# A change to a kernel

A Trainium2 kernel in raw Bass. Each change is traced through the code before it is run; then its result is given, and at the end why.

## The inputs

From the reference program:

~~~python
D_MODEL = 1024
BATCH = 1
SEQ = 1024
DEPTH = 2
GRID_W = 64
HEAD_DIM = 64
N_HEADS_A = D_MODEL // (2 * HEAD_DIM)
N_HEADS_B = D_MODEL // (4 * HEAD_DIM)
N_GROUPS_C = D_MODEL // (4 * HEAD_DIM)
WIDTH_A = N_HEADS_A * HEAD_DIM
WIDTH_B = N_HEADS_B * HEAD_DIM
WIDTH_C = N_GROUPS_C * HEAD_DIM
MIX_WIDTH = WIDTH_A + WIDTH_B + WIDTH_C
N_HEADS_TOTAL = MIX_WIDTH // HEAD_DIM
IN_WIDTH = 3 * WIDTH_A + 2 * WIDTH_B + WIDTH_C
NA_ROWS_MAX = 8
NA_COLS = 16
CHUNK = 128
D_FF = -(-8 * D_MODEL // (3 * 256)) * 256
EPS = 1e-6
NEG_INF = -1e9
kernel_name = "hybrid_natten_gmlp_fnet_encoder"
_drawn_inputs = setup_inputs
def setup_inputs(seed: int = 0) -> dict:
    key = jax.random.key(seed)
    ks = jax.random.split(key, 16)
    f32 = jnp.float32
    nrm = lambda k, shp, sc: jax.random.normal(k, shp, f32) * sc
    return {
        "x": jax.random.normal(ks[0], (BATCH, SEQ, D_MODEL), f32),
        "norm_mix_g": 1.0 + nrm(ks[1], (DEPTH, D_MODEL), 0.05),
        "w_in": nrm(ks[2], (DEPTH, D_MODEL, IN_WIDTH), D_MODEL ** -0.5),
        "rpb": nrm(ks[3], (DEPTH, N_HEADS_A, 2 * NA_ROWS_MAX - 1, 2 * NA_COLS - 1), 0.5),
        "gmlp_ln_g": 1.0 + nrm(ks[4], (DEPTH, WIDTH_B), 0.05),
        "gmlp_ln_b": nrm(ks[5], (DEPTH, WIDTH_B), 0.02),
        "w_spatial": nrm(ks[6], (DEPTH, N_HEADS_B, CHUNK, CHUNK), CHUNK ** -0.5),
        "b_spatial": 1.0 + nrm(ks[7], (DEPTH, N_HEADS_B, CHUNK), 0.1),
        "head_norm_g": 1.0 + nrm(ks[8], (DEPTH, MIX_WIDTH), 0.05),
        "w_out": nrm(ks[9], (DEPTH, MIX_WIDTH, D_MODEL), MIX_WIDTH ** -0.5),
        "norm_ffn_g": 1.0 + nrm(ks[10], (DEPTH, D_MODEL), 0.05),
        "w_gate": nrm(ks[11], (DEPTH, D_MODEL, D_FF), D_MODEL ** -0.5),
        "w_up": nrm(ks[12], (DEPTH, D_MODEL, D_FF), D_MODEL ** -0.5),
        "w_down": nrm(ks[13], (DEPTH, D_FF, D_MODEL), D_FF ** -0.5),
        "final_norm_g": 1.0 + nrm(ks[14], (D_MODEL,), 0.05),
    }
def setup_inputs(seed=0):
    import zlib
    import numpy as np
    out = dict(_drawn_inputs(seed))
    spreads = {}
    factors = {'gmlp_ln_g': 3.389, 'gmlp_ln_b': 7.662}
    for name, (base, spread) in spreads.items():
        noise = np.random.default_rng([zlib.crc32(name.encode()), seed]).standard_normal(out[name].shape)
        drawn = base * np.exp(spread * noise) if base else spread * noise
        out[name] = __import__('jax').numpy.asarray(drawn.astype(out[name].dtype))
    for name, factor in factors.items():
        out[name] = (out[name] * factor).astype(out[name].dtype)
    return out
~~~

## The kernel

This version passes the check below. Parts that the changes do not touch are left out, as marked.

~~~python
from contextlib import ExitStack
import numpy as np
import concourse.bass as bass
from concourse import mybir
F32 = mybir.dt.float32
F32R = mybir.dt.float32r
F16 = mybir.dt.float16
ALU = mybir.AluOpType
ACT = mybir.ActivationFunctionType
AX_X = mybir.AxisListType.X
P = 128
D, S, DEPTH = 1024, 1024, 2
KT_D = D // P
HALF = 512
DH = 64
# ... lines 16 to 40 left out
OUT_P, OUT_M, PIECES = 18, 26, 34
# ... lines 42 to 51 left out
OUT_ORDER = [4, 5, 6, 7, 0, 1, 2, 3]
FFT_STEPS = 13
K_MAJOR = [(k, h) for k in range(KT_D) for h in range(2)]
LAST_FIRST = [(k, 1) for k in range(KT_D)] + [(k, 0) for k in range(KT_D)]
# ... lines 56 to 81 left out
X_ADDS = 44
def x_final(k, h):
    return (20, 28)[k >= 4] + k % 4 + 1 if h else (36, 40)[k >= 4] + k % 4 + 1
# ... lines 85 to 91 left out
AT = dict(
    X=0, HH=32, HL=64,
    QH=96, KH=112, QL=128, KL=32, RAW=64, SQ=120,
    TW=96, EO=112, Z=120, T=128, AB=128, SQB=128,
    VN=96, UV=144, XC=160, VB0=152, VB1=160,
    ACC=192, RM=196, BIAS0=176, BIAS1=188, L=168, OT=174,
# ... lines 98 to 107 left out
def build(nc, x, win, wout, wom, wg, wu, wd, bias, wsp, bsp, lng, lnb, gmix, ghead, gffn, gfin,
          tw, bd, ident, out):
    ctx = ExitStack()
    with ctx:
        def at(name, kb, shape, dt=F32):
            return nc.alloc_sbuf_tensor_at(name, shape, dt, offset=BASE + int(kb * KB))
        X = at("x_res", AT["X"], [P, KT_D, S])
        HH = at("h_hi", AT["HH"], [P, KT_D, S], F32R)
        HL = at("h_lo", AT["HL"], [P, KT_D, S], F32R)
# ... lines 117 to 126 left out
        MB, MC = UV[:, 0], XC[:, :, :]
        BIAS = [at(f"bias{n}", AT[f"BIAS{n}"], [P, HA, NKEY]) for n in range(2)]
        SQB = at("mix_sq", AT["SQB"], [P, 2, 8, WB])
        SQ = at("x_sq", AT["SQ"], [P, 4, HALF])
        ACC = at("x_sq_sum", AT["ACC"], [P, 2, HALF])
        RM = at("rstd_mix", AT["RM"], [P, 2, HALF])
# ... lines 133 to 138 left out
        L = at("logits", AT["L"], [P, 4, NKEY])
        OT = at("att_tok", AT["OT"], [P, HA, DH])
# ... lines 141 to 144 left out
        OUTS = at("out_t", AT["HH"], [P, KT_D, S])
# ... lines 146 to 172 left out
        ONES = keep("ones", [P, P])
# ... lines 174 to 179 left out
        RT = keep("rstd_tok", [P, 8])
# ... lines 181 to 187 left out
        GM = keep("g_mix", [P, KT_D])
        GH = keep("g_head", [P, KT_D])
        GF = keep("g_ffn", [P, KT_D])
        GO = keep("g_final", [P, KT_D])
# ... lines 192 to 201 left out
        B = [ctx.enter_context(nc.psum_tensor(f"bank{i}", [P, HALF], F32)) for i in range(8)]
        def sem(name):
            return ctx.enter_context(nc.semaphore(name))
        x_landed = {k: sem(f"x_landed{k}") for k in (0, 1, 2, 4, 6)}
        const_landed = sem("const_landed")
        layer_landed, gm_landed = sem("layer_landed"), sem("gm_landed")
        tw_landed, v_stored = sem("tw_landed"), sem("v_stored")
        bias_landed = [[sem(f"bias{n}_landed{x}") for x in range(2)] for n in range(2)]
        vb_landed = [sem("vb_landed0"), sem("vb_landed1")]
        w_landed = [sem(f"w_landed{s}") for s in range(SLOTS)]
        w_hi, w_ready, w_used = sem("w_hi"), sem("w_ready"), sem("w_used")
        memsets = sem("memsets")
        dve_passed = sem("dve_passed")
        x_hi_made, x_lo_made, x_squared, x_summed, x_ssq, x_rms, x_rstd = (
            sem(x) for x in ("x_hi_made", "x_lo_made", "x_squared", "x_summed", "x_ssq", "x_rms", "x_rstd"))
        acc_full = sem("acc_full")
        rt_var, rt_made = sem("rt_var"), sem("rt_made")
        xc_act, xc_dve, z_ev, v_act, v_dve = (
            sem(x) for x in ("xc_act", "xc_dve", "z_ev", "v_act", "v_dve"))
        q_raw, q_hi, q_lo, k_raw, k_hi, k_lo = (
            sem(x) for x in ("q_raw", "q_hi", "q_lo", "k_raw", "k_hi", "k_lo"))
        ln_stat, ln_var, ln_rstd, ln_step = sem("ln_stat"), sem("ln_var"), sem("ln_rstd"), sem("ln_step")
        sp_full, mb_made = sem("sp_full"), sem("mb_made")
        fft_step = sem("fft_step")
        dft_full, ab_act, ab_dve, cd_full, cd_done, mc_made = (
            sem("dft_full"), sem("ab_act"), sem("ab_dve"), sem("cd_full"), sem("cd_done"), sem("mc_made"))
        hs_sq, hs_red, hs_var, hs_rstd, hs_norm = (
            sem("hs_sq"), sem("hs_red"), sem("hs_var"), sem("hs_rstd"), sem("hs_norm"))
        bt_full, bt_hi, bt_lo = sem("bt_full"), sem("bt_hi"), sem("bt_lo")
        s_full, l_made, p_made, pt_full, pt_dve, pt_act, pv_done = (
            sem(x) for x in ("s_full", "l_made", "p_made", "pt_full", "pt_dve", "pt_act", "pv_done"))
        o_copied, o_turned = sem("o_copied"), sem("o_turned")
        o_eps, o_sq, o_red, o_var, o_rstd, o_norm = (
            sem(x) for x in ("o_eps", "o_sq", "o_red", "o_var", "o_rstd", "o_norm"))
        ot_full, raw_made, mix_hi, mix_lo = (sem(x) for x in ("ot_full", "raw_made", "mix_hi", "mix_lo"))
        out_full, out_added = sem("out_full"), sem("out_added")
        y_squared, y_summed, y_ssq, y_var, y_rstd, y_r = (
            sem(x) for x in ("y_squared", "y_summed", "y_ssq", "y_var", "y_rstd", "y_r"))
        op_raw, op_hi, op_lo = sem("op_raw"), sem("op_hi"), sem("op_lo")
        gu_landed = [[sem(f"w_{'gu'[mx]}{i}_landed") for i in range(2)] for mx in range(2)]
        s_sum, s_hi, s_lo, step_done = sem("s_sum"), sem("s_hi"), sem("s_lo"), sem("step_done")
        p1_copied, hid_made, silu_made = sem("p1_copied"), sem("hid_made"), sem("silu_made")
        hid_stored = {n: sem(f"{n}_stored") for n in OPERAND}
        t_landed = [sem(f"t_landed{i}") for i in range(T_RING)]
        t_hi, t_lo = sem("t_hi"), sem("t_lo")
        wd_landed = {n: sem(f"wd_{n}") for n in ("a11_0", "a11_1", "a11_2", "a21_0", "a21_1", "a12")}
        early_landed = {p: sem(f"early{p}_landed") for p in (1, 2)}
# ... lines 249 to 254 stand in the diff
        block = ctx.enter_context(nc.Block())
        def half(h):
            return slice(h * HALF, (h + 1) * HALF)
        def grid(ap):
            return ap.rearrange("p (r c) -> p r c", c=GW)
        def x_ready(e, l, k, h):
            if l:
                e.wait_ge(x_added, (l - 1) * X_ADDS + x_final(k, h))
            else:
                e.wait_ge(x_landed[k if k < 2 else k - k % 2], 16)
        def split_nth(l, p):
            return l * PIECES + SPLIT_ORDER.index(p) + 1
        def used_nth(l, p):
            return l * len(USED_ORDER) + USED_ORDER.index(p) + 1
        def made(l, p, name):
            return l * NI * PER_PAIR + EVENT_NTH[p, name] + 1
        def chosen(p, j, name):
            if p == 1 and name in ("ag", "au"):
                return name + "2"
            if p == 1 and j < 4 and name == "g11":
                return "x0"
# ... lines 276 to 306 left out
        def batch_out(t, b):
            k, q = 4 + b // 2, b % 2
            if b < 4:
                return t[:, k, half(q)]
# ... lines 311 to 319 left out
        def _(sp):
# ... lines 321 to 339 left out
            def load_out(l, p):
                s = ALL_SLOT[p]
                src = wout[l, OUT_ORDER[p - OUT_P]] if p < OUT_M else wom[l, p - OUT_M]
                sp.dma_start(WR[s][:, :], src).then_inc(w_landed[s], 16)
# ... lines 344 to 363 left out
            sp.wait_ge(x_landed[KT_D - 2], 16)
            load_constants(0)
            for l in range(DEPTH):
# ... lines 367 to 370 left out
                if not l:
                    for dst, src in ((GO, gfin), (IDENT, ident)):
                        sp.dma_start(dst[:, :], src).then_inc(const_landed, 16)
# ... lines 374 to 483 left out
                    store_hidden(l, p, "b22", "g22", "m22")
                    store_hidden(l, p, "t2", "x0", "t2")
                    store_hidden(l, p, "t3", "x1", "t3")
                    if p < 2:
                        sp.wait_ge(hid_stored["b11"], 16 * (l * NI + p + 2))
                        sp.dma_start(HID["g11"][:, :], hscr["b11"][p + 1]).then_inc(early_landed[p + 1], 16)
                    store_hidden(l, p, "b21", "g21", "m21")
                    store_hidden(l, p, "t4", "t4", "t4")
                    if p == 0:
                        sp.wait_ge(p1_stored, 32 * (l + 1))
                        for mx in range(2):
                            sp.dma_start(HID[("ag", "au")[mx]][:, :], pscr[mx]).then_inc(early_landed[2], 16)
                for r in range(5, DN_STEPS):
                    load_hidden(l, r)
                    if l + 1 < DEPTH:
                        if r == 20:
                            for n in OPERAND:
                                sp.wait_ge(hid_stored[n], 16 * (l + 1) * NI)
                            load_constants(l + 1)
                            load_piece(l + 1, 0)
                        if r == 66:
# ... lines 505 to 512 stand in the diff
            nc.gpsimd.memset(ONES[:, :], 1.0).then_inc(memsets, 1)
            nc.gpsimd.memset(NHALF[:, :], -0.5).then_inc(memsets, 1)
            nc.gpsimd.memset(EPS_T[:, :], EPS).then_inc(memsets, 1)
            pool.wait_ge(memsets, 3)
            def piece_lo(l, p):
                s = ALL_SLOT[p]
                pool.wait_ge(w_hi, split_nth(l, p))
                nc.gpsimd.tensor_tensor(WL[s][:, :], WR[s][:, :], WH[s][:, :], ALU.subtract).then_inc(w_ready, 1)
            def ffn_rstd(n):
                pool.wait_ge(y_var, n)
                nc.gpsimd.tensor_tensor(RTF[:, :], RTF[:, :], NHALF[:, 0:4], ALU.pow).then_inc(y_rstd, 1)
            pool.wait_ge(w_ready, 1)
            piece_lo(0, 1)
            for l in range(DEPTH):
                piece_lo(l, 2)
                pool.wait_ge(rt_var, l + 1)
                nc.gpsimd.tensor_tensor(RT[:, :], RT[:, :], NHALF[:, 0:8], ALU.pow).then_inc(rt_made, 1)
                for p in (3, 4, 5, 6, 7, 8):
                    piece_lo(l, p)
                pool.wait_ge(ln_var, l + 1)
                nc.gpsimd.tensor_tensor(LR[:, :], LR[:, :], NHALF[:, 0:8], ALU.pow).then_inc(ln_rstd, 1)
                for p in (14, 15, 9, 10, 12, 11):
                    piece_lo(l, p)
                for n in range(2):
                    pool.wait_ge(hs_var, l * 2 + n + 1)
                    nc.gpsimd.tensor_tensor(SR[:, :], SS[:, :], NHALF[:, :], ALU.pow).then_inc(hs_rstd, 1)
                    if n == 0:
                        piece_lo(l, 13)
                for p in (17, 16):
                    piece_lo(l, p)
                for t in range(8):
                    pool.wait_ge(o_var, l * 8 + t + 1)
                    nc.gpsimd.tensor_tensor(SR[:, 0:HA], SS[:, 0:HA], NHALF[:, 0:HA], ALU.pow).then_inc(o_rstd, 1)
                    if t in (2, 5, 6):
                        piece_lo(l, {2: 18, 5: 19, 6: 20}[t])
                for p in range(21, 30):
                    piece_lo(l, p)
                ffn_rstd(2 * l + 1)
                for p in range(30, PIECES):
                    piece_lo(l, p)
                ffn_rstd(2 * l + 2)
                if l + 1 < DEPTH:
                    piece_lo(l + 1, 0)
                    pool.wait_ge(t_lo, (l + 1) * DN_STEPS)
# ... lines 557 to 562 stand in the diff
                act.dma_start(X[:, k, :], x[k]).then_inc(x_landed[k], 16)
            for k in range(2, KT_D, 2):
                act.dma_start(X[:, k:k + 2, :], x[k:k + 2].rearrange("k p n -> p k n")).then_inc(x_landed[k], 16)
            act.wait_ge(memsets, 3)
            nc.scalar.activation(JUNK[:, :], EPS_T[:, :], ACT.Copy)
            def x_hi(l, k, h):
                x_ready(act, l, k, h)
                nc.scalar.activation(HH[:, k, half(h)], X[:, k, half(h)], ACT.Copy,
                                     scale=GM[:, k:k + 1]).then_inc(x_hi_made, 1)
            def x_square(l, i):
                order = X_ORDER[l]
                k, h = order[i]
                x_ready(act, l, k, h)
                if i >= 4:
                    act.wait_ge(x_summed, l * 14 + summed(order, i - 4))
                nc.scalar.activation(SQ[:, i % 4, :], X[:, k, half(h)], ACT.Square).then_inc(x_squared, 1)
            def rms(l):
                for h in range(2):
                    act.wait_ge(x_ssq, l * 3 + h + 1)
                    nc.scalar.activation(RM[:, h, :], B[4 + h][:, :], ACT.Sqrt, scale=1.0 / D,
                                         bias=EPS_T[:, :]).then_inc(x_rms, 1)
            def piece_hi(l, p):
                s = ALL_SLOT[p]
                act.wait_ge(w_landed[s], 16 * (l * PER_SLOT[s] + nth_in_slot(p) + 1))
                nc.scalar.activation(WH[s][:, :], WR[s][:, :], ACT.Copy).then_inc(w_hi, 1)
            def ring_hi(l, q):
# ... lines 589 to 616 left out
                nc.scalar.activation(SH[q % W_RING][:, :], weight_block(q), ACT.Copy).then_inc(s_hi, 1)
            def hidden_hi(l, r):
                t = r % T_RING
                act.wait_ge(t_landed[t], 16 * (l * NI + r // T_RING + 1))
                nc.scalar.activation(TH[t][:, :], TR[t][:, :], ACT.Copy).then_inc(t_hi, 1)
# ... lines 622 to 626 left out
            def load_down(l, block, p0, p1, landed):
                src = wd[l].rearrange("(i f) p n -> f p i n", f=2)[(0, 0, 1, 1)[block], :, p0:p1,
                                                                 (0, 512, 0, 512)[block]:(512, 1024, 512, 1024)[block]]
                act.dma_start(WD[:, block, p0:p1, :], src).then_inc(wd_landed[landed], 16)
# ... lines 631 to 644 left out
            def y_square(l, i):
# ... lines 646 to 650 left out
                nc.scalar.activation(SQF[i % 3][:, :], X[:, m, half(h)], ACT.Square).then_inc(y_squared, 1)
            def operand_hi(l, n, k):
# ... lines 653 to 658 left out
                src = {"b11": B11_RAW, "b21": B21_RAW, "t1": T1_RAW, "t2": T2_RAW, "b22": H22, "t3": T3_RAW,
                       "t4": T4_RAW}[name]
                nc.scalar.activation(OPH[name][:, k, :], src[:, k, :], ACT.Copy).then_inc(op_hi, 1)
# ... lines 662 to 668 left out
            for l in range(DEPTH):
# ... lines 670 to 677 left out
                for b in (0, 1, 4, 5):
                    act.wait_ge(acc_full, l * 40 + (b | 1) + 1)
                    nc.scalar.activation(XC[:, b, :], B[b // 2][:, (b % 2) * WB:(b % 2 + 1) * WB], ACT.Copy,
                                         scale=RT[:, b:b + 1]).then_inc(xc_act, 1)
                for p in (3, 4, 5, 6):
                    piece_hi(l, p)
                for n, b in enumerate(BANKS):
                    act.wait_ge(acc_full, l * 40 + 8 + n + 1)
                    nc.scalar.activation(UV[:, :, b, :], B[b][:, :].rearrange("p (u n) -> p u n", u=2),
                                         ACT.Gelu_apprx_tanh, scale=RT[:, b:b + 1]).then_inc(z_ev, 1)
                for b in range(4):
                    act.wait_ge(dft_full, l * 8 + b + 1)
                    nc.scalar.activation(AB[:, 0, 2 * b:2 * b + 2, :], B[4 + b][:, :], ACT.Copy).then_inc(ab_act, 1)
                for p in (7, 8, 14, 15, 9, 10):
                    piece_hi(l, p)
                for n, b in enumerate(BANKS):
                    if b % 2 == 0:
                        act.wait_ge(acc_full, l * 40 + 16 + n + 1)
                        nc.scalar.activation(VN[:, b, :], B[b][:, :], ACT.Copy,
                                             scale=RT[:, b:b + 1]).then_inc(v_act, 1)
                act.wait_ge(cd_full, l * 2 + 2)
                for b in range(4):
                    nc.scalar.activation(MC[:, 2 * b:2 * b + 2, :], B[b][:, :].rearrange("p (a n) -> p a n", a=2),
                                         ACT.Copy).then_inc(mc_made, 1)
# ... lines 702 to 710 left out
                for n, b in enumerate(BANKS):
                    act.wait_ge(q_raw, l * 8 + n + 1)
                    nc.scalar.activation(q_view(QH, b), q_view(QR_, b), ACT.Copy).then_inc(q_hi, 1)
                piece_hi(l, 16)
                nc.scalar.activation(JUNK[:, :], EPS_T[:, :], ACT.Exp)
                for b in range(8):
                    act.wait_ge(k_raw, l * 8 + b + 1)
                    nc.scalar.activation(KH_[:, b // 2, half(b % 2)], KR_[:, b // 2, half(b % 2)],
                                         ACT.Copy).then_inc(k_hi, 1)
                def mixed_hi(h):
                    act.wait_ge(s_full, l * 64 + 64)
                    act.wait_ge(raw_made, l * 8 + 7 + h)
                    for k in range(NP):
                        nc.scalar.activation(HH[:, k, half(h)], RAW[:, k, half(h)], ACT.Copy,
                                             scale=GH[:, k:k + 1]).then_inc(mix_hi, 1)
                def probs(t):
# ... lines 727 to 729 left out
                    nc.scalar.activation(L[:, t % 4, :], L[:, t % 4, :], ACT.Exp, scale=-1.0,
                                         bias=NM[:, t % 4:t % 4 + 1],
                                         accum_out=SUM[:, (t // 8) % 2, t % 8:t % 8 + 1]).then_inc(p_made, 1)
                for i in range(41):
                    if i < 32:
                        probs(2 * i)
                    if 1 <= i < 33:
# ... lines 737 to 740 left out
                        nc.scalar.activation(PT[:, t % 4, :], B[3][:, 0:NKEY], ACT.Copy).then_inc(pt_act, 1)
                    if i < 32:
                        probs(2 * i + 1)
                    if i < 8:
# ... lines 745 to 747 left out
                        nc.scalar.activation(batch_out(HH, b), batch_in(b), ACT.Copy,
                                             scale=GH[:, k:k + 1]).then_inc(bt_hi, 1)
# ... lines 750 to 754 left out
                    if i >= 12 and i % 4 == 0:
                        tile = (i - 12) // 4
                        act.wait_ge(ot_full, l * 8 + tile + 1)
                        nc.scalar.activation(raw_out(tile),
                                             B[6 + tile % 2][:, :].rearrange("p (k r c) -> p k r c", k=NP, c=QC),
                                             ACT.Copy).then_inc(raw_made, 1)
# ... lines 761 to 798 left out
                def gate_up(s):
                    p, j = ORDER[s - 1]
                    if j < 2:
# ... lines 802 to 804 left out
                        else:
                            act.wait_ge(y_ssq, 2 * l + 2)
                        if p == 2 and l:
                            act.wait_ge(hid_stored[("b22", "b21")[j]], 16 * l * NI)
                        nc.scalar.activation(HID[chosen(p, j, ("ag", "au")[j])][:, :], B[gate_up_bank(p, 1, j)][:, :],
                                             ACT.Copy).then_inc(p1_copied, 1)
# ... lines 811 to 823 left out
                            operand_hi(l, chunk, k)
                for r in range(DN_STEPS):
                    prepare_hi(l, GU_STEPS + r + LEAD)
                    if r == 2:
                        act.wait_ge(step_done, l * STEPS + GU_STEPS)
                        load_down(l, 2, 0, NI, "a12")
                    if r in (12, 13):
                        for j in (2 * (r - 12), 2 * (r - 12) + 1):
                            act.wait_ge(x_added, l * X_ADDS + j + 1)
                            nc.scalar.activation(UT[:, j, :], B[(0, 1, 2, 6)[j]][:, :], ACT.Copy).then_inc(u1_copied, 1)
                    i = r - 58
                    if l + 1 < DEPTH:
                        if r == 30:
                            piece_hi(l + 1, 0)
                            act.wait_ge(gm_landed, (l + 2) * 16)
                        if r == 70:
                            piece_hi(l + 1, 1)
                    if 0 <= i < 8 or 10 <= i < 14:
                        i -= 2 * (i >= 10)
                        if l + 1 < DEPTH:
                            x_hi(l + 1, *X_ORDER[l + 1][i])
# ... lines 845 to 850 stand in the diff
                for h in range(2):
                    dve.wait_ge(x_rms, l * 2 + h + 1)
                    nc.vector.reciprocal(RM[:, h, :], RM[:, h, :]).then_inc(x_rstd, 1)
            def x_lo(l, i):
                k, h = X_ORDER[l][i]
                dve.wait_ge(x_hi_made, l * 16 + i + 1)
                nc.vector.scalar_tensor_tensor(out=HL[:, k, half(h)], in0=X[:, k, half(h)], scalar=GM[:, k:k + 1],
                                               in1=HH[:, k, half(h)], op0=ALU.mult, op1=ALU.subtract)\
                    .then_inc(x_lo_made, 1)
            def x_sum(l, i):
                order = X_ORDER[l]
                h = order[i][1]
                first = [j for j, (_, hh) in enumerate(order) if hh == h][:2]
                if i == first[0]:
                    return
                dve.wait_ge(x_squared, l * 16 + i + 1)
                before = sum(order[j] != next(o for o in order if o[1] == order[j][1]) for j in range(i))
                if i == first[1]:
                    nc.vector.tensor_tensor(ACC[:, h, :], SQ[:, first[0] % 4, :], SQ[:, i % 4, :], ALU.add)\
                        .then_inc(x_summed, 1)
                else:
                    dve.wait_ge(x_summed, l * 14 + before)
                    nc.vector.tensor_tensor(ACC[:, h, :], ACC[:, h, :], SQ[:, i % 4, :], ALU.add)\
                        .then_inc(x_summed, 1)
            def final_variance(h):
                n = 2 * DEPTH + 2 - h
                dve.wait_ge(y_ssq, n)
                if not h:
                    dve.wait_ge(y_r, n - 1)
                nc.vector.tensor_scalar(RTF[:, :], B[3][:, 0:4], 1.0 / D, EPS, ALU.mult, ALU.add).then_inc(y_var, 1)
            def final_scale(k, h):
                dve.wait_ge(y_r, 2 * DEPTH + 2 - h)
                dve.wait_ge(x_added, (DEPTH - 1) * X_ADDS + x_final(k, h))
                nc.vector.scalar_tensor_tensor(out=OUTS[:, k, half(h)], in0=X[:, k, half(h)], scalar=GO[:, k:k + 1],
                                               in1=B[5 - h][:, :], op0=ALU.mult, op1=ALU.mult).then_inc(out_made, 1)
# ... lines 886 to 939 left out
            for i in range(16):
                x_lo(0, i)
                x_sum(0, i)
            for l in range(DEPTH):
                if l:
                    for i in range(12, 16):
                        x_lo(l, i)
                        x_sum(l, i)
                dve.wait_ge(layer_landed, (l + 1) * (7 * 16))
                dve.wait_ge(x_ssq, l * 3 + 3)
                nc.vector.tensor_scalar(RT[:, :], B[6][:, 0:8], 1.0 / D, EPS, ALU.mult, ALU.add).then_inc(rt_var, 1)
                dve.wait_ge(rt_made, l + 1)
                for b in (2, 3, 6, 7):
                    dve.wait_ge(acc_full, l * 40 + (b | 1) + 1)
                    nc.vector.tensor_scalar(XC[:, b, :], B[b // 2][:, (b % 2) * WB:(b % 2 + 1) * WB], RT[:, b:b + 1],
                                            None, ALU.mult).then_inc(xc_dve, 1)
# ... lines 956 to 973 left out
                for z, t, s, o, op in ((1, 2, c, 4, ALU.add), (3, 2, -c, 4, ALU.add),
                                       (5, 3, -c, 6, ALU.subtract), (7, 3, -c, 6, ALU.add)):
                    fft(nc.vector.scalar_tensor_tensor(out=Z[:, z, :], in0=T[:, t, :], scalar=s, in1=EO[:, o, :],
                                                       op0=ALU.mult, op1=op))
# ... lines 978 to 992 left out
                for b in range(8):
                    nc.vector.tensor_scalar(UV[:, 1, b, :], UV[:, 1, b, :], MV[:, b, 0:1], LR[:, b:b + 1],
                                            ALU.subtract, ALU.mult).then_inc(ln_step, 1)
                dve.wait_ge(ln_step, l * 10 + 8)
                nc.vector.tensor_tensor(UV[:, 1], UV[:, 1],
                                        LNG[:, :].rearrange("p (a n) -> p a n", a=1).to_broadcast([P, 8, WB]),
                                        ALU.mult).then_inc(ln_step, 1)
# ... lines 1000 to 1003 left out
                for n, b in enumerate(BANKS):
                    if b % 2:
                        dve.wait_ge(acc_full, l * 40 + 16 + n + 1)
                        nc.vector.tensor_scalar(VN[:, b, :], B[b][:, :], RT[:, b:b + 1], None,
                                                ALU.mult).then_inc(v_dve, 1)
                for h in range(HB):
                    dve.wait_ge(sp_full, l * HB + h + 1)
                    u = UV[:, 0, :, h * DH:(h + 1) * DH]
                    nc.vector.scalar_tensor_tensor(
                        out=u, in0=B[4 + h][:, :].rearrange("p (n d) -> p n d", d=DH), scalar=BSP[:, h:h + 1],
                        in1=u, op0=ALU.add, op1=ALU.mult).then_inc(mb_made, 1)
                def head_norm(n, m, sq):
# ... lines 1016 to 1020 left out
                    nc.vector.tensor_scalar(SS[:, :], SS[:, :], 1.0 / DH, EPS, ALU.mult, ALU.add).then_inc(hs_var, 1)
                def head_scale(n, m):
                    dve.wait_ge(hs_rstd, l * 2 + n + 1)
                    v = m.rearrange("p n (h d) -> p (n h) d", d=DH)
                    nc.vector.tensor_tensor(v, v, SR[:, :].rearrange("p (g a) -> p g a", a=1)
                                            .to_broadcast([P, 32, DH]), ALU.mult).then_inc(hs_norm, 1)
# ... lines 1027 to 1030 left out
                for n, b in enumerate(BANKS):
                    dve.wait_ge(acc_full, l * 40 + 24 + n + 1)
                    nc.vector.tensor_tensor(q_view(QR_, b), q_bank(b, B[b][:, :]), q_bank(b, RM[:, b % 2, :]),
                                            ALU.mult).then_inc(q_raw, 1)
# ... lines 1035 to 1037 left out
                def key_rest(b):
                    dve.wait_ge(k_hi, l * 8 + b + 1)
                    nc.vector.tensor_tensor(KL[:, b // 2, half(b % 2)], KR_[:, b // 2, half(b % 2)],
                                            KH_[:, b // 2, half(b % 2)], ALU.subtract).then_inc(k_lo, 1)
                for b in range(8):
                    dve.wait_ge(acc_full, l * 40 + 32 + b + 1)
                    nc.vector.scalar_tensor_tensor(out=KR_[:, b // 2, half(b % 2)], in0=B[b][:, :],
                                                   scalar=DH ** -0.5, in1=RM[:, b % 2, :],
                                                   op0=ALU.mult, op1=ALU.mult).then_inc(k_raw, 1)
                    if b < 7:
                        key_rest(b)
                def mixed_lo(h):
                    for k in range(NP):
                        dve.wait_ge(mix_hi, l * 8 + 4 * h + k + 1)
                        nc.vector.scalar_tensor_tensor(out=HL[:, k, half(h)], in0=RAW[:, k, half(h)],
                                                       scalar=GH[:, k:k + 1], in1=HH[:, k, half(h)],
                                                       op0=ALU.mult, op1=ALU.subtract).then_inc(mix_lo, 1)
                for i in range(39):
# ... lines 1056 to 1075 left out
                    if 1 <= i <= 8:
# ... lines 1077 to 1079 left out
                        nc.vector.scalar_tensor_tensor(out=batch_out(HL, b), in0=batch_in(b), scalar=GH[:, k:k + 1],
                                                       in1=batch_out(HH, b), op0=ALU.mult,
# ... lines 1082 to 1089 left out
                    if 7 <= i < 39 and i % 4 == 3:
# ... lines 1091 to 1097 left out
                        nc.vector.scalar_tensor_tensor(out=S2[:, :], in0=s, scalar=EPS, in1=s, op0=ALU.mult,
                                                       op1=ALU.mult).then_inc(o_eps, 1)
                    if i >= 8 and i % 4 == 0:
# ... lines 1101 to 1106 left out
                        nc.vector.scalar_tensor_tensor(out=SS[:, 0:HA], in0=SS[:, 0:HA], scalar=1.0 / DH,
                                                       in1=S2[:, :], op0=ALU.mult, op1=ALU.add).then_inc(o_var, 1)
                    if i >= 9 and i % 4 == 1:
                        tile = (i - 9) // 4
                        dve.wait_ge(o_rstd, l * 8 + tile + 1)
                        nc.vector.tensor_tensor(OT[:, :, :], B[6 + tile % 2][:, :].rearrange("p (h d) -> p h d", d=DH),
                                                SR[:, 0:HA].rearrange("p (h a) -> p h a", a=1)
                                                .to_broadcast([P, HA, DH]), ALU.mult).then_inc(o_norm, 1)
# ... lines 1115 to 1117 left out
                def add_out(i):
                    h, m = divmod(i, 8)
                    dve.wait_ge(out_full, l * 16 + i + 1)
                    nc.vector.tensor_tensor(X[:, m, half(h)], B[m % 6 if h else m][:, :], X[:, m, half(h)],
                                            ALU.add).then_inc(out_added, 1)
                def y_sum(i):
                    dve.wait_ge(y_squared, l * 16 + i + 1)
                    if i % 8 == 1:
                        if i > 8:
                            dve.wait_ge(y_ssq, 2 * l + 1)
# ... lines 1128 to 1133 left out
                def y_variance(h):
                    dve.wait_ge(y_ssq, 2 * l + h + 1)
                    if h:
                        dve.wait_ge(y_r, 2 * l + 1)
                    nc.vector.tensor_scalar(RTF[:, :], B[6][:, 0:4], 1.0 / D, EPS, ALU.mult, ALU.add).then_inc(y_var, 1)
                def normed(dst, k, x_k, h):
                    dve.wait_ge(y_r, 2 * l + h + 1)
                    dve.wait_ge(out_added, l * 16 + 8 * h + x_k + 1)
                    nc.vector.scalar_tensor_tensor(out=dst[:, k, :], in0=X[:, x_k, half(h)], scalar=GF[:, x_k:x_k + 1],
                                                   in1=B[7 - h][:, :], op0=ALU.mult, op1=ALU.mult).then_inc(op_raw, 1)
                def operand_lo(n, k):
                    name = OPERAND[n]
                    dve.wait_ge(op_hi, l * 28 + 4 * n + k + 1)
                    src = {"b11": B11_RAW, "b21": B21_RAW, "t1": T1_RAW, "t2": T2_RAW, "b22": H22, "t3": T3_RAW,
                           "t4": T4_RAW}[name]
                    nc.vector.tensor_tensor(OPL[name][:, k, :], src[:, k, :], OPH[name][:, k, :], ALU.subtract)\
# ... lines 1150 to 1237 left out
                def gate_up(s):
# ... lines 1239 to 1248 left out
                    def combine(dst, bank, src, op=ALU.add):
                        event(nc.vector.tensor_tensor(g[dst][:, :], B[bank][:, :], g[src][:, :], op))
                    def gate_by(dst, src, event_made):
                        dve.wait_ge(silu_made, l * NI * 4 + SILU_NTH[p, event_made] + 1)
                        event(nc.vector.tensor_tensor(g[dst][:, :], g[dst][:, :], g[src][:, :], ALU.mult))
# ... lines 1254 to 1320 left out
                def down(r):
# ... lines 1322 to 1330 left out
                    def add(k, h, j, own):
                        full(j)
                        if own:
                            dve.wait_ge(x_added, l * X_ADDS + own)
                        nc.vector.tensor_tensor(X[:, k, half(h)], B[banks[j]][:, :], X[:, k, half(h)], ALU.add)\
                            .then_inc(x_added, 1)
                    def combine(j, own):
                        full(j)
                        if own:
                            dve.wait_ge(x_added, l * X_ADDS + own)
                        nc.vector.tensor_tensor(UT[:, j, :], B[banks[j]][:, :], UT[:, j, :], ALU.add)\
                            .then_inc(x_added, 1)
                    def add_sum(k, h, j, own):
                        dve.wait_ge(x_added, l * X_ADDS + own)
                        nc.vector.tensor_tensor(X[:, k, half(h)], UT[:, j, :], X[:, k, half(h)], ALU.add)\
                            .then_inc(x_added, 1)
# ... lines 1347 to 1386 left out
                    if s in (1, 6):
                        mixed_operand({1: 2, 6: 3}[s])
                    if s in (10, 14, 16):
                        last_operands({10: 4, 14: 5, 16: 6}[s])
                gate_up(GU_STEPS)
                for r in range(DN_STEPS):
                    down(r)
                    ring_sum(l, GU_STEPS + r + LEAD + 1)
                    prepare_lo(l, GU_STEPS + r + LEAD)
                    i = r - 59
                    if 0 <= i < 8 or 10 <= i < 14:
                        i -= 2 * (i >= 10)
                        x_sum(l + 1, i)
                        if l + 1 < DEPTH and (i < 3 or i >= 8):
                            x_lo(l + 1, i)
                    if l + 1 < DEPTH and 63 <= r < 68:
                        x_lo(l + 1, r - 60)
                    if l + 1 == DEPTH and r == 72:
                        final_variance(1)
                        dve.wait_ge(const_landed, 2 * 16)
                    if l + 1 == DEPTH and r == 74:
# ... lines 1408 to 1417 stand in the diff
            pe.wait_ge(memsets, 3)
            def sum_features(l, h):
                nc.tensor.matmul(B[4 + h][:, :], ONES[:, :], ACC[:, h, :], start=True, stop=True).then_inc(x_ssq, 1)
            def token_sums(out, acc, done):
                for t in range(4):
                    mm = nc.tensor.matmul(out[:, t:t + 1], acc[:, t * P:(t + 1) * P], ONES[:, 0:1], start=True, stop=True)
                mm.then_inc(done, 1)
            def spread_rstd(bank, n):
                pe.wait_ge(y_rstd, n)
                for t in range(4):
                    mm = nc.tensor.matmul(bank[:, t * P:(t + 1) * P], RTF[:, t:t + 1].to_broadcast([P, P]), IDENT[:, :],
                                          start=True, stop=True)
                mm.then_inc(y_r, 1)
            def split3(bank, lh, ll, rh, rl, start, stop):
                nc.tensor.matmul(bank, lh, rh, start=start, stop=False)
                nc.tensor.matmul(bank, lh, rl, start=False, stop=False)
                return nc.tensor.matmul(bank, ll, rh, start=False, stop=stop)
            for l in range(DEPTH):
                def wait_piece(p):
                    pe.wait_ge(w_ready, split_nth(l, p))
                    return ALL_SLOT[p]
                def piece_done(p, mm):
                    if p in USED_ORDER:
                        mm.then_inc(w_used, 1)
                for k in range(KT_D):
# ... lines 1443 to 1445 left out
                    if k == KT_D - 1:
                        pe.wait_ge(x_summed, (l + 1) * 14)
                        if l:
                            pe.wait_ge(x_added, l * X_ADDS)
                        sum_features(l, 0)
                        sum_features(l, 1)
                        for b in range(8):
                            mm = nc.tensor.matmul(B[6][:, b:b + 1], ACC[:, b // 4, (b % 4) * P:(b % 4 + 1) * P],
                                                  ONES[:, 0:1], start=True, stop=True)
                        mm.then_inc(x_ssq, 1)
                    pe.wait_ge(x_lo_made, l * 16 + max(X_ORDER[l].index((k, h)) for h in range(2)) + 1)
                    for b in range(8):
                        m = slice(b * P, (b + 1) * P)
                        if l and k == 0 and b % 2 == 0:
                            pe.wait_ge(x_added, (l - 1) * X_ADDS + 40 + b // 2 + 1)
                        mm = split3(B[b // 2][:, (b % 2) * WB:(b % 2 + 1) * WB], HH[:, k, m], HL[:, k, m],
                                    WH[s][:, w], WL[s][:, w], k == 0 and b % 2 == 0, k == KT_D - 1 and b % 2 == 1)
                        if k == KT_D - 1:
# ... lines 1464 to 1466 left out
                def project(g, bank_free, order=BANKS):
                    def product(k, b):
# ... lines 1469 to 1471 left out
                        if GROUPS[g] in "qk":
                            m, h = slice(b // 2 * P, (b // 2 + 1) * P), half(b % 2)
                            return split3(B[b][:, :], wh[:, m], wl[:, m], HH[:, k, h], HL[:, k, h],
                                          k == 0, k == KT_D - 1)
                        m = slice(b * P, (b + 1) * P)
                        return split3(B[b][:, :], HH[:, k, m], HL[:, k, m], wh, wl, k == 0, k == KT_D - 1)
# ... lines 1478 to 1488 left out
                    for b in order:
                        for k in range(4, KT_D):
# ... lines 1491 to 1605 left out
                def turn_batch(i):
# ... lines 1607 to 1611 left out
                    src = (MB, MC)[b // 4]
                    f, q = divmod(b % 4, 2)
                    for n in range(4):
                        mm = nc.tensor.transpose(B[6 + b % 2][:, n * P:(n + 1) * P],
                                                 src[:, 4 * q + n, f * P:(f + 1) * P], IDENT[:, :])
                    mm.then_inc(bt_full, 1)
                def out_product(p, k, m, h, bank, start, stop):
                    s = ALL_SLOT[p]
                    w = slice(m * P, (m + 1) * P)
                    return split3(B[bank][:, :], WH[s][:, w], WL[s][:, w], HH[:, k, half(h)], HL[:, k, half(h)],
# ... lines 1622 to 1662 left out
                for n in range(3, KT_D):
# ... lines 1664 to 1667 left out
                    for b in range(8):
                        mm = out_product(OUT_P + n, k, b, 0, b, False, n == KT_D - 1)
                        if n == KT_D - 1:
# ... lines 1671 to 1673 left out
                for m in range(8):
                    wait_piece(OUT_M + m)
                    pe.wait_ge(out_added, l * 16 + (m + 1 if m < 6 else m + 3))
                    for n, k in enumerate(OUT_ORDER):
                        mm = out_product(OUT_M + m, k, k, 1, m % 6, n == 0, n == KT_D - 1)
                        if n + 1 == KT_D:
                            mm.then_inc(out_full, 1)
                        if m == 2 and n == 1:
                            pe.wait_ge(y_summed, l * 14 + 7)
                            pe.wait_ge(out_added, l * 16 + 8)
                            token_sums(B[6], ACCF, y_ssq)
                    if m == 2:
                        spread_rstd(B[7], 2 * l + 1)
                def gate_up(q):
# ... lines 1688 to 1718 left out
                    for k in range(4):
                        if p == 0 and mx == 0:
                            pe.wait_ge(op_lo, l * 28 + 4 * n + k + 1)
                        if q == 0 and k == 3:
                            pe.wait_ge(y_summed, l * 14 + 14)
                            pe.wait_ge(y_rstd, 2 * l + 1)
                            token_sums(B[6], ACCF, y_ssq)
                        if q == 1 and k == 3:
                            spread_rstd(B[6], 2 * l + 2)
# ... lines 1728 to 1731 left out
                def down(r):
# ... lines 1733 to 1736 left out
                    for j in range(4):
                        bank = ((0, 1, 2, 6) if i % 2 == 0 else (3, 4, 5, 7))[j]
                        if p == 0:
# ... lines 1740 to 1746 left out
                            else:
                                pe.wait_ge(x_added, l * X_ADDS + {3: 8, 4: 12, 5: 20, 6: 24}[i] + j + 1)
# ... lines 1749 to 1753 left out
                    mm.then_inc(step_done, 1)
                def last_steps():
                    for r in range(DN_STEPS - LAST, DN_STEPS):
                        pe.wait_ge(s_lo, l * STEPS + GU_STEPS + r + 1)
                        pe.wait_ge(t_lo, l * DN_STEPS + r + 1)
                    for j in range(4):
                        bank = (0, 1, 2, 6)[j]
                        w = slice(j * P, (j + 1) * P)
                        for r in range(DN_STEPS - LAST, DN_STEPS):
                            s, t = (GU_STEPS + r) % W_RING, r % T_RING
                            mm = split3(B[bank][:, :], SH[s][:, w], SL[s][:, w], TH[t][:, :], TL[t][:, :],
                                        False, r == DN_STEPS - 1)
                        mm.then_inc(step_done, 1)
                        if j == 0 and l + 1 == DEPTH:
                            spread_rstd(B[4], 2 * DEPTH + 1)
                for q in range(GU_STEPS):
                    gate_up(q)
                for r in range(DN_STEPS - LAST):
                    down(r)
                    if l + 1 == DEPTH and r == 71:
                        pe.wait_ge(x_summed, DEPTH * 14 + 7)
# ... lines 1775 to 1782 stand in the diff
    a = np.arange(8)[None, :, None]
    c = np.arange(P)[None, None, :]
    th = 2 * np.pi * (b * (a + 8 * c) % S) / S
    sign = np.where(np.arange(8) > 4, -1.0, 1.0)[None, :, None]
    tw = np.stack([np.concatenate([np.cos(th), -np.sin(th)], 2),
                   np.concatenate([np.sin(th), np.cos(th)], 2) * sign], 2)
    f = np.arange(P)
    same = f[:, None] // DH == f[None, :] // DH
    ph = 2 * np.pi * ((f[:, None] % DH) * (f[None, :] % DH) % DH) / DH
    scale = (S * DH) ** -0.5
    bd = np.stack([np.cos(ph) * same * scale, np.sin(ph) * same * scale], 1)
    return dict(tw=tw.astype(np.float32), bd=bd.astype(np.float32), ident=np.eye(P, dtype=np.float32))
def features(g):
    return np.ascontiguousarray(np.swapaxes(g.reshape(g.shape[:-1] + (KT_D, P)), -1, -2))
def lay_out(x, norm_mix_g, w_in, rpb, gmlp_ln_g, gmlp_ln_b, w_spatial, b_spatial, head_norm_g, w_out,
            norm_ffn_g, w_gate, w_up, w_down, final_norm_g):
    ff = (DEPTH, KT_D, P, FT, P)
    bias = np.full((DEPTH, 6, P, HA, KR, KC), NEG, np.float32)
    qr, qc = np.divmod(np.arange(P), QC)
    for g in range(6):
        rr, j = g // 3, COMBO.index(g % 3)
        row, col = (QR * rr + qr)[:, None, None], (QC * j + qc)[:, None, None]
# ... lines 1805 to 1810 left out
    return dict(
        x=np.ascontiguousarray(x[0].T).reshape(KT_D, P, S),
        win=w_in.reshape(DEPTH, KT_D, P, IN_W), wout=w_out.reshape(DEPTH, KT_D, P, D),
        wom=np.ascontiguousarray(w_out.reshape(DEPTH, KT_D, P, KT_D, P).transpose(0, 3, 2, 1, 4)).reshape(
            DEPTH, KT_D, P, D),
        wg=np.ascontiguousarray(w_gate.reshape(ff).transpose(0, 3, 2, 1, 4)).reshape(DEPTH, FT, P, D),
        wu=np.ascontiguousarray(w_up.reshape(ff).transpose(0, 3, 2, 1, 4)).reshape(DEPTH, FT, P, D),
        wd=w_down.reshape(DEPTH, FT, P, D),
        bias=bias.reshape(DEPTH, 6, P, HA, NKEY),
        wsp=np.ascontiguousarray(w_spatial.transpose(0, 3, 1, 2)),
        bsp=np.ascontiguousarray(b_spatial.transpose(0, 2, 1)),
        lng=np.ascontiguousarray(np.broadcast_to(gmlp_ln_g[:, None], (DEPTH, P, WB))),
        lnb=np.ascontiguousarray(np.broadcast_to(gmlp_ln_b[:, None], (DEPTH, P, WB))),
        gmix=features(norm_mix_g), ghead=features(head_norm_g), gffn=features(norm_ffn_g),
        gfin=features(final_norm_g), **constants())
def kernel(**inputs):
# ... lines 1827 to 1832 left out
    args["out"] = nc.dram_tensor("out_t_dram", (KT_D, P, S), F32, kind="ExternalOutput").ap()
# ... lines 1834 to 1836 left out
~~~

## The check

Each version is built for the chip and then run in the instruction-level simulator with its race detector on. The run must end, and the outputs must be finite and agree with the reference within bounds. A version can fail by a data race, a semaphore race, a deadlock, NaN or inf, wrong values, a read of memory that it has not written, or a refusal by the build. The simulator fills memory that was never written with NaN and refuses most reads of bytes that still belong to an earlier tile.

## Change 1, to the kernel above

~~~diff
--- before.py
+++ after.py
@@ -249,6 +249,7 @@
         p1_stored = sem("p1_stored")
         bank_full, x_added, u1_copied = sem("bank_full"), sem("x_added"), sem("u1_copied")
         out_made, stored = sem("out_made"), sem("stored")
+        x_scaled, spread_copied, out_pool = sem("x_scaled"), sem("spread_copied"), sem("out_pool")
         vscr = nc.dram_tensor("v_scratch", (S, WA), F32, kind="Internal").ap()
         hscr = {n: nc.dram_tensor(f"hidden_{n}", (NI, P, HALF), F32, kind="Internal").ap() for n in OPERAND}
         pscr = nc.dram_tensor("first_products", (2, P, HALF), F32, kind="Internal").ap()
@@ -505,8 +506,15 @@
                             sp.wait_ge(x_added, l * X_ADDS + 36)
                             load_piece(l + 1, 1)
             for n, (k, h) in enumerate(LAST_FIRST):
-                sp.wait_ge(out_made, n + 1)
-                sp.dma_start(out[k, :, half(h)], OUTS[:, k, half(h)]).then_inc(stored, 16)
+                if h:
+                    sp.wait_ge(out_made, n + 1)
+                    sp.dma_start(out[k, :, half(h)], OUTS[:, k, half(h)]).then_inc(stored, 16)
+            for k in (2, 3, 4, 0, 5, 6, 1, 7):
+                if k < 2:
+                    sp.wait_ge(out_pool, k + 1)
+                else:
+                    sp.wait_ge(out_made, KT_D + k - 1)
+                sp.dma_start(out[k, :, half(0)], OUTS[:, k, half(0)]).then_inc(stored, 16)
             sp.wait_ge(stored, 16 * 16)
         @block.gpsimd
         def _(pool):
@@ -557,6 +565,11 @@
                     piece_lo(l + 1, 1)
             for h in range(2):
                 ffn_rstd(2 * DEPTH + h + 1)
+            for k in range(2):
+                pool.wait_ge(x_scaled, k + 1)
+                pool.wait_ge(spread_copied, 1)
+                nc.gpsimd.tensor_tensor(OUTS[:, k, half(0)], OUTS[:, k, half(0)], ACC[:, 1, :], ALU.mult)\
+                    .then_inc(out_pool, 1)
         @block.scalar
         def _(act):
             for k in range(2):
@@ -845,6 +858,13 @@
                         x_square(l + 1, i)
             for i in range(12, 16):
                 x_square(DEPTH, i)
+                if i > 13:
+                    k = i - 14
+                    act.wait_ge(x_added, (DEPTH - 1) * X_ADDS + x_final(k, 0))
+                    nc.scalar.activation(OUTS[:, k, half(0)], X[:, k, half(0)], ACT.Copy,
+                                         scale=GO[:, k:k + 1]).then_inc(x_scaled, 1)
+            act.wait_ge(y_r, 2 * DEPTH + 2)
+            nc.scalar.activation(ACC[:, 1, :], B[5][:, :], ACT.Copy).then_inc(spread_copied, 1)
         @block.vector
         def _(dve):
             def invert(l):
@@ -1408,10 +1428,8 @@
                         for k in range(KT_D):
                             final_scale(k, 1)
                 down(DN_STEPS)
-            for i in range(12, 16):
-                x_sum(DEPTH, i)
             final_variance(0)
-            for k in range(KT_D):
+            for k in range(2, KT_D):
                 final_scale(k, 0)
         @block.tensor
         def _(pe):
@@ -1775,8 +1793,16 @@
                         pe.wait_ge(x_added, l * X_ADDS + 40)
                         token_sums(B[3], ACC[:, 1, :], y_ssq)
                 last_steps()
-            pe.wait_ge(x_summed, DEPTH * 14 + 14)
-            token_sums(B[3], ACC[:, 0, :], y_ssq)
+            pe.wait_ge(x_summed, DEPTH * 14 + 10)
+            pe.wait_ge(y_var, 2 * DEPTH + 1)
+            for n in range(5):
+                if n:
+                    pe.wait_ge(x_squared, DEPTH * 16 + 12 + n)
+                src = SQ[:, n - 1, :] if n else ACC[:, 0, :]
+                for t in range(4):
+                    mm = nc.tensor.matmul(B[3][:, t:t + 1], src[:, t * P:(t + 1) * P], ONES[:, 0:1],
+                                          start=n == 0 and t == 0, stop=n == 4 and t == 3)
+            mm.then_inc(y_ssq, 1)
             spread_rstd(B[5], 2 * DEPTH + 2)
 def constants():
     b = np.arange(P)[:, None, None]
~~~

### Trace

**1. The hunks.**
- Hunk 1 adds the semaphores `x_scaled`, `spread_copied` and `out_pool`.
- Hunk 2 (SP) keeps the half-1 stores. Half-0 stores go out in the order 2, 3, 4, 0, 5, 6, 1, 7 and wait on `out_pool` (k<2) or `out_made`.
- Hunk 3 (GpSimd) multiplies `OUTS[:, k, half(0)]` by `ACC[:, 1, :]` for k = 0, 1.
- Hunk 4 (ScalarE) writes `OUTS[:, k, half(0)]` from `X` scaled by `GO`, then copies `B[5]` into `ACC[:, 1, :]`.
- Hunk 5 (VectorE) drops `x_sum(DEPTH, 12..15)`. `final_scale(k, 0)` now runs for k = 2..7.
- Hunk 6 (TensorE) accumulates `B[3][:, 0:4]` from `ACC[:, 0, :]` and `SQ` slots 0..3, with waits on `x_summed`, `y_var` and `x_squared`.

**2. Store counts.** The half-1 `final_scale` calls give `out_made` 1..8, matching `n + 1` for n = 0..7. Half 0 gives 9 for k=2, 11 for k=4 and 14 for k=7. The wait `KT_D + k - 1` is 9, 11 and 14. `out_pool` reaches 1 and 2 for k = 0, 1. There are 8 + 8 stores of 16, which makes 256 = `16 * 16`. The counts agree.

**3. `x_summed` and which squares remain.** Each layer makes 16 − 2 = 14 sums. For l=2, i = 0..11 contain both skipped firsts, giving 10 sums and a total of 38 = `DEPTH * 14 + 10`. `X_ORDER` is left out. The wait `x_summed, DEPTH * 14 + 7` before the half-1 `token_sums` means half 1 is complete after 7 sums, so i = 0..7 are half 1 and i = 8..15 are half 0. `ACC[:, 0, :]` then holds squares 8..11, and squares 12..15 sit in `SQ` slots `i % 4` = 0..3. The removed block held only waits on `x_squared` and `x_summed`. The remaining `x_square(DEPTH, i)` waits concern sums up to i − 4 = 11, which still run, so no wait starves.

**4. The new accumulation.** The waits `DEPTH * 16 + 12 + n` are 45, 46, 47 and 48. Square i brings `x_squared` to 32 + i + 1, which is 45 for i=12 (slot 0, n=1) and 48 for i=15 (slot 3, n=4). Only the matmul with n=0, t=0 has `start`. The Trainium skill, "PSUM — Partial Sum Buffer", states that this clears the bank's written-bits and that later groups on disjoint columns overwrite first and accumulate afterwards. Columns 1..3 overwrite at n=0, and all four columns add at n = 1..4. `last_steps` writes banks 0, 1, 2, 6 and 4, and the next `start` is on `B[5]`, so nothing clears `B[3]` midway. Matmuls complete in program order by the same page, so one `y_ssq` increment (to 6) covers all twenty. The earlier reader of `B[3]`, `final_variance(1)`, raises `y_var` to 2·2 + 1 = 5, which the new `pe.wait_ge(y_var, 2 * DEPTH + 1)` requires. This place closes.

**5. `ACC[:, 1, :]` rewritten by ScalarE.** Its last reader is the half-1 `token_sums` on TensorE, and its last writer is the `x_sum` that those matmuls wait for. `act.wait_ge(y_r, 6)` follows `spread_rstd(B[5], 6)`, a later matmul. GpSimd reads `ACC` in SBUF, which is legal, after `spread_copied`. The ordering holds here.

**6. ScalarE writes into `OUTS`, which lies on `HH` and so may overlay FFN buffers.** The waits are `x_added >= 44 + x_final(k, 0)`, that is 44 + 37 = 81 and 44 + 38 = 82. These are the same values as `dve.wait_ge(x_added, (DEPTH - 1) * X_ADDS + x_final(k, h))`. The wait on `y_r` 6 is absent, but `x_square(DEPTH, 14)` and `x_square(DEPTH, 15)` stand just before on the same queue with their `x_ready` waits. If these are k = 6, 7 of half 0, the waits are 44 + 43 = 87 and 88, which follow the `last_steps` banks. The FFN offsets and the exact order are left out, so an overlap with a late reader cannot be settled from the printed lines.

**7. `GO` on ScalarE.** `GO` is loaded under `const_landed`, and the printed wait is `dve.wait_ge(const_landed, 2 * 16)` at r=72 on VectorE. The `x_added` values 81 and above come from `down(DN_STEPS)`, later on that queue, so the order carries through the semaphore. Copy with a `[P, 1]` scale is the form `x_hi` uses with `GM`, and the operand is fp32 in SBUF. No fault arises.

**8. GpSimd neighbours.** The two products follow `ffn_rstd(6)` and share no bytes with `RTF`. They write different k and each waits on `x_scaled`. There is no cycle: `ffn_rstd(6)` → `y_rstd` 6 → `spread_rstd` → `y_r` 6 → copy → `spread_copied`. The values are X·GO·rstd, as before.

**9. Two readers of `B[5]`.** ScalarE runs `act.wait_ge(y_r, 2 * DEPTH + 2)` and then `nc.scalar.activation(ACC[:, 1, :], B[5][:, :], ACT.Copy)`. VectorE's `final_scale(k, 0)` runs `dve.wait_ge(y_r, 2 * DEPTH + 2 - h)`, which is also 6, and reads `in1=B[5 - h][:, :]`, which is `B[5]`. Does anything separate them?
- VectorE's other wait is `x_added`, already met: for k=2 it is 44 + 39 = 83, its own earlier increment.
- VectorE never waits on `spread_copied`; only GpSimd does.
- ScalarE never waits on `out_made`.

Both engines are released by the same increment and read all 128 partitions and all 512 columns of bank 5. VectorE does so six times in a row. The Trainium skill, "PSUM — Partial Sum Buffer", states that a ScalarE read together with a VectorE read of one bank and quadrant raises the collision error and returns wrong data, reads against reads included. The passing code keeps such pairs apart: for `XC`, ScalarE takes b = 0, 1, 4, 5 (banks 0, 2) and VectorE takes b = 2, 3, 6, 7 (banks 1, 3). Before the change only VectorE read the spread in bank 5. Now two engines read it with nothing ordering them.

**10. Weighing.** The counts, the accumulation flags and the reuse of `ACC` close. The early `OUTS` write in step 6 is a possible fault that the printed lines do not settle, and it would also be a race. The unordered pair of reads on `B[5]` in step 9 exists on every schedule. The forecast is a PSUM bank conflict on bank 5 at the kernel's tail, reported as a data race.

Verdict before the run: it fails with a data race (chance of passing: 14 in 100).

### Result

The version failed with a data race.

~~~text
PsumBankConflict: PSUM bank conflict (core 0): DVE READ(bank5) and the earlier Activation READ(bank5) both use PSUM bank 5, partitions 0-31, and nothing orders them: the earlier instruction is Activation instruction #1363 and engine DVE is only synchronized with Activation instructions through #1361.
Prior Instruction I-5079 : ACT Activation wait:S[y_r]>=6 out=[dt.float32@x_sq_sum_66_set+512:[[1024, 128], [1, 512]]] in=[dt.float32@bank5_set:[[512, 128], [1, 512]], 0, 1, 0] func=ActivationFunctionType.Copy  update:S[spread_copied]++1
Current Instruction I-10644 : DVE TensorScalarPtr wait:S[x_added]>=83 out=[dt.float32@out_t_114_set+2048:[[8192, 128], [1, 512]]] in=[dt.float32@x_res_49_set+2048:[[8192, 128], [1, 512]], dt.float32@g_final_214_set+2:[[8, 128], [1, 1]], dt.float32@bank5_set:[[512, 128], [1, 512]]] op0=AluOpType.mult reverse0=False op1=AluOpType.mult reverse1=False apply_transpose=False is_tensor_scalar_addr=False is_scalar_tensor_tensor=True is_tensor_tensor_scan=False negate_second_output=False  update:S[out_made]++1
~~~

## Trying a fix

Step 9 found it: the earlier read is ScalarE's copy of bank 5 (`y_r` 6), the current one VectorE's `final_scale(2, 0)` (`x_added` 83). VectorE must wait for `spread_copied` 1, after `final_variance(0)`, since the copy depends on that variance.

~~~diff
--- before.py
+++ after.py
@@ -1430,4 +1430,5 @@
                 down(DN_STEPS)
             final_variance(0)
+            dve.wait_ge(spread_copied, 1)
             for k in range(2, KT_D):
                 final_scale(k, 0)
~~~

The copy finishes before any of VectorE's six reads of `B[5]` starts. No cycle arises: `y_var` 6 precedes the new wait and leads through `y_rstd`, `y_r` and the copy to `spread_copied` 1. Counts and values stay unchanged. The remaining risk is a hidden fault in the early `OUTS` writes over buffers whose offsets are left out, though the likely waits of 87 and 88 before them put most of the `last_steps` matmuls behind. A pass is likely. Chance of passing: 90 in 100.

The patched version passed the check.

The run confirms that the wait on `spread_copied` orders the bank 5 reads and brings no deadlock; the patched version was not run on a chip. The patch cures the fault and keeps the whole change. It gives up only the overlap of `final_scale(2, 0)` with the ScalarE copy. A ScalarE wait for `out_made` 14 before the copy would order the pair too. The forecast's 87 and 88 rest on the left-out `X_ORDER`, as "likely" says.

## Why change 1 failed

The rule comes from the Trainium skill, "PSUM — Partial Sum Buffer", and the message agrees with it: two engines may not use one bank and quadrant at once, reads against reads included. On a chip, overlapping reads raise the collision error and mostly return wrong data (not run). Before the change `final_scale` was the only reader of the spread in `B[5]`, so `y_r` alone was enough.

The trace in hindsight. Step 9 decided it.

Step 7 is false in "values 81 and above come from `down(DN_STEPS)`". TensorE waits `x_added` ≥ 44 + 40 = 84 before the half-1 `token_sums`, which `final_variance(1)` needs at r=72. Values 81 to 84 therefore precede `dve.wait_ge(const_landed, 2 * 16)`. The order for `GO` likely comes from the preceding `x_square` waits.

Steps 3 and 6 inferred the left-out `X_ORDER`, and step 6 lacked the FFN offsets. The patched version keeps the early `OUTS` write and the `GO` read unchanged, and the simulator reported neither.

To carry over. When a change gives part of a PSUM bank's evacuation to a second engine, list every engine that reads that bank after the same semaphore value. ScalarE and VectorE reads of one bank and quadrant need something that orders them, directly or through other waits, or else different banks or quadrants, even though both only read.
